# A change to a kernel

A Trainium2 kernel in raw Bass. Each change is traced through the code before it is run; then its result is given, and at the end why.

## The inputs

From the reference program:

~~~python
D_MODEL = 1024
BATCH = 1
SEQ = 256
DEPTH = 1
HEAD_DIM = 64
N_MOBA_HEADS = 6
N_DIFF_HEADS = 6
N_SB_HEADS = 6
DIFF_QK_DIM = HEAD_DIM // 2
MOBA_BLOCK = 256
MOBA_TOPK = 3
MOBA_Q_CHUNK = 64
Q_BLOCK = 128
D_FF = 2816
N_BRANCH = 3
LN_EPS = 1e-5
SUBLN_EPS = 1e-5
MOBA_W = N_MOBA_HEADS * HEAD_DIM
DIFF_QK_W = N_DIFF_HEADS * 2 * DIFF_QK_DIM
DIFF_V_W = N_DIFF_HEADS * HEAD_DIM
SB_W = N_SB_HEADS * HEAD_DIM
IN_SIZES = (MOBA_W, MOBA_W, MOBA_W, DIFF_QK_W, DIFF_QK_W, DIFF_V_W, SB_W, SB_W, SB_W, N_BRANCH * D_MODEL)
N_IN = 3 * MOBA_W + 2 * DIFF_QK_W + DIFF_V_W + 3 * SB_W + N_BRANCH * D_MODEL
F32 = jnp.float32
DEPTH_2 = 2
N_A_LAYERS = DEPTH_2 // 2
N_B_LAYERS = DEPTH_2 - N_A_LAYERS
CONV_WIDTH = 3
N_HEADS = 16
HEAD_DIM_2 = D_MODEL // N_HEADS
N_KV_GROUPS = 4
HEADS_PER_GROUP = N_HEADS // N_KV_GROUPS
CMP_BLOCK = 32
CMP_STRIDE = 16
CMP_HIDDEN = 4 * HEAD_DIM_2
SEL_BLOCK = 64
N_SELECT = 16
WINDOW = 512
N_KV_SLOTS = 6
QUERY_CHUNK = 32
EPS = 1e-6
def setup_inputs(seed=0):
    out = dict(first_inputs(seed))
    for name, value in second_inputs(seed + 1).items():
        if name != "x":
            out[name + "_2"] = value
    return out
def setup_inputs(seed=0):
    import zlib
    import numpy as np
    out = dict(_drawn_inputs(seed))
    spreads = {}
    factors = {'b_gate': 8.0,
     'diff_lambda': 3.325,
     'diff_subln_g': 8.0,
     'ffn_norm_2': 3.505,
     'kv_norm_2': 8.0,
     'cmp_pos_2': 2.876,
     'cmp_b1_2': 41.066,
     'k_norm_2': 8.0,
     'q_norm_2': 8.0}
    for name, (base, spread) in spreads.items():
        noise = np.random.default_rng([zlib.crc32(name.encode()), seed]).standard_normal(out[name].shape)
        drawn = base * np.exp(spread * noise) if base else spread * noise
        out[name] = __import__('jax').numpy.asarray(drawn.astype(out[name].dtype))
    for name, factor in factors.items():
        out[name] = (out[name] * factor).astype(out[name].dtype)
    return out
~~~

## The kernel

This version passes the check below. Parts that the changes do not touch are left out, as marked.

~~~python
from contextlib import ExitStack
import concourse.bass as bass
from concourse import mybir
F32 = mybir.dt.float32
F32R = mybir.dt.float32r
BF16 = mybir.dt.bfloat16
ALU = mybir.AluOpType
ACT = mybir.ActivationFunctionType
AX = mybir.AxisListType
P = 128
D = 1024
KC = D // P
S = 256
NT = S // P
# ... lines 15 to 21 left out
HD = 64
BW = 384
BC = BW // P
# ... lines 25 to 33 left out
GROUPS = 4
PER_GROUP = 4
# ... lines 36 to 45 left out
def two_block_kernel(nc, t, out):
# ... lines 47 to 50 left out
    with ExitStack() as ctx:
        def sb(name, shape, dt=F32):
            return ctx.enter_context(nc.sbuf_tensor(name, shape, dt))
        def sem(name):
            return ctx.enter_context(nc.semaphore(name))
# ... lines 56 to 62 left out
        z_sb = sb("z_sb", [P, NT, D])
# ... lines 64 to 72 left out
        causal = sb("causal", [P, P], BF16)
# ... lines 74 to 76 left out
        ident_b = sb("ident_b", [P, P], BF16)
        cols = sb("cols", [P, 80])
        bank = [ctx.enter_context(nc.psum_tensor(f"bank{i}", [P, 512], F32)) for i in range(8)]
        Y = [[bank[2], bank[3]], [bank[6], bank[7]]]
# ... lines 81 to 99 left out
        k_sel = sb("k_sel", [P, 2, S])
        k_win = sb("k_win", [P, 2, S])
        v_sel = sb("v_sel", [P, NT, S])
        v_win = sb("v_win", [P, NT, S])
# ... lines 104 to 106 left out
        v_cmp = sb("v_cmp", [P, GROUPS, PER_GROUP * HD])
        xc_hi, xc_lo, hid_row, cmp_w2, hid, hid_v, key_sq, key_ms, cmp_bias, kc_sq, kc_ms = layer_memory([
# ... lines 109 to 111 left out
            ("hid_v", [P, 2, GROUPS, PER_GROUP, 32], F32),
# ... lines 113 to 116 left out
        wg, wg_hi, wg_lo, branch_gate, q_ms, qT, sel_p, sel_pT, cmp_p, cmp_pT, cmp_mask, cmp_valid, cmp_row, sel_max, sel_sum, \
            sel_coef, sel_add = layer_memory([
                ("wg", [P, KC, 3 * NQ], F32), ("wg_hi", [P, KC, 3 * NQ], F32R), ("wg_lo", [P, KC, 3 * NQ], F32R),
                ("branch_gate", [P, NT, 3 * NQ], F32), ("q_ms", [P, 2, 2, NQ], F32),
                ("qT", [P, 2, PER_GROUP, S], F32),
# ... lines 122 to 124 left out
                ("sel_max", [P, 2, 8], F32), ("sel_sum", [P, 2, NT, PER_GROUP], F32), ("sel_coef", [P, 2, NT, PER_GROUP], F32),
                ("sel_add", [P, 512], F32)])
        q_n = sel_pT[:].rearrange("p a b c -> p (a b c)")[:, 0:NT * D].rearrange("p (t n c) -> p t n c", t=NT, n=2)
        gate_rows = sel_add[0:3 * NQ, 0:S]
        cmp_l = sel_add[:].rearrange("p (t h n) -> p t h n", t=NT, h=NQ)
# ... lines 130 to 215 left out
        cmp_masked = sem("cmp_masked")
# ... lines 217 to 227 left out
        cmp_exped = sem("cmp_exped")
        cmp_weighted = sem("cmp_weighted")
        cmpT_psum = sem("cmpT_psum")
# ... lines 231 to 236 stand in the diff
        selT_psum = sem("selT_psum")
        selT_act = sem("selT_act")
        selT_dve = sem("selT_dve")
        sel_out = sem("sel_out")
        attended = sem("attended")
# ... lines 242 to 284 left out
        def operand(n):
            return x_sb if n in (0, 1, 2) else z_sb
# ... lines 287 to 298 left out
        def normed_at(n, tt, which=None):
# ... lines 300 to 305 left out
        QKV = {"q, k of moba": ([(0, 256), (256, 256)], 4, 0), "k of moba, q of diff": ([(512, 256), (1152, 256)], 4, 4),
# ... lines 307 to 310 left out
        TILES = [("v of moba, sb",), ("v of diff",), ("q, k of moba",), ("k of moba, q of diff",), ("q, k of diff",),
                 ("gate", MOBA, 0), ("gate", MOBA, 1), ("q, k of sb",), ("branch", MOBA, 0), ("branch", MOBA, 1),
                 ("k, v of sb",), ("gate", DIFF, 0), ("gate", DIFF, 1), ("branch", DIFF, 0), ("branch", DIFF, 1),
                 ("gate", STICK, 0), ("gate", STICK, 1), ("branch", STICK, 0), ("branch", STICK, 1)]
        MIX_SLABS = [(i, kh) for i, what in enumerate(TILES[:16]) for kh in range(1 if what[0] == "branch" else 2)]
# ... lines 316 to 321 left out
        MOBA_GATED = MIX_SLABS.index((TILES.index(("gate", MOBA, 1)), 1))
# ... lines 323 to 337 left out
        def ends(d):
            tile, kh = MIX_SLABS[d]
            return tile if kh == 1 or TILES[tile][0] == "branch" else None
        def branch_slab(b, half):
            return MIX_SLABS.index((TILES.index(("branch", b, half)), 0))
# ... lines 343 to 350 left out
        Q_IN = [[0, 1], [6, 7]]
        Q_T = [[1, 2], [6, 7]]
        SCORES = [[3, 4, 5], [0, 1, 2]]
# ... lines 354 to 359 stand in the diff
            both = t["ffn_w_gate_up_2"][(f - 2) // 2, (f - 2) % 2]
            return both[:, 0:FF], both[:, FF:2 * FF], t["ffn_w_down_2"][(f - 2) // 2, (f - 2) % 2]
        def half_rows(w, kh):
# ... lines 363 to 365 left out
        def width_of(k):
            n = max(m for m in range(len(phases)) if first_slab[m] <= k)
            d = k - first_slab[n]
            narrow = phases[n] == MIXER and d < len(MIX_SLABS) and TILES[MIX_SLABS[d][0]][0] in ("v of diff", "branch")
# ... lines 370 to 372 left out
        def _(sp):
# ... lines 374 to 415 left out
            for n, kind in enumerate(phases):
                s0 = first_slab[n]
                if kind == FFN:
                    gate, up, down = ffn_weights(ffn_number[n])
                    def gate_up(j, kh):
                        def pieces(slot):
                            dst = raw[:, slot, :].rearrange("p (k n) -> p k n", k=4)
                            at = slice(256 * j, 256 * (j + 1))
                            return [(dst[:, :, 0:256], half_rows(gate, kh)[:, :, at]),
# ... lines 425 to 430 left out
                    if n == 0:
                        for at, src in ((CONV_W, t["conv_w_2"][0].rearrange("w (k p) -> (w k) p", p=P)),
                                        (POS, t["cmp_pos_2"].rearrange("a (c q) d -> (a c) (q d)", q=2)),
                                        (CMP_B, t["cmp_b1_2"].rearrange("a (b p) -> (a b) p", p=P))):
                            sp.dma_start(z_sb[at:at + src.shape[0], 0, 0:P], src).then_inc(loaded_rows, 16)
                        for at, src in ((Q_NORM, t["q_norm_2"]), (K_NORM, t["k_norm_2"]), (SUBLN, t["diff_subln_g"])):
                            for twice in range(2):
                                sp.dma_start(z_sb[at:at + src.shape[0], 0, twice * HD:(twice + 1) * HD], src).then_inc(loaded_rows, 16)
                        sp.dma_start(z_sb[:, 1, 0:P], t["diff_lambda"][0].rearrange("a d -> (a d)").partition_broadcast(P)).then_inc(loaded_lam, 16)
# ... lines 440 to 445 left out
                elif kind == MIXER:
                    w = t["w_in"][0]
                    for d, (tile, kh) in enumerate(MIX_SLABS):
# ... lines 449 to 453 left out
                        if what[0] == "gate":
                            c0 = GATE0 + what[1] * D + what[2] * 512
                            load(s0 + d, columns(w, kh, [(c0, 256), (c0 + 256, 256)]))
                        elif what[0] == "branch":
# ... lines 458 to 479 left out
                elif kind == KV:
                    w = t["kv_w_2"]
                    for d, (pair, kh) in enumerate(((1, 0), (1, 1), (2, 0), (0, 0), (0, 1), (2, 1))):
                        load(s0 + d, columns(w, kh, [(512 * pair, 256), (512 * pair + 256, 256)]))
# ... lines 484 to 512 left out
        def _(pool):
# ... lines 514 to 518 left out
            pool.tensor_copy(ident_b[:], ident[:]).then_inc(consts, 1)
# ... lines 520 to 580 left out
        def _(act):
# ... lines 582 to 588 left out
            def split_to(k):
                while highs[0] <= k:
                    split(highs[0])
                    highs[0] += 1
# ... lines 593 to 631 left out
            for n, kind in enumerate(phases):
                s0 = first_slab[n]
                if kind == MIXER:
                    def tile_out(tile):
                        what = TILES[tile]
                        if what[0] in QKV:
                            _, blocks, first = QKV[what[0]]
# ... lines 639 to 787 left out
                if kind == KV:
# ... lines 789 to 795 left out
                    def keys_out(slot, used):
                        v = (v_sel, v_win)[slot]
# ... lines 798 to 833 left out
                if kind == NSA:
                    act.wait_ge(loaded_wg, 16)
                    nc.scalar.activation(wg_hi[:], wg[:], ACT.Copy).then_inc(wg_high, 1)
                    def squares(j, tt):
# ... lines 838 to 841 left out
                        nc.scalar.activation(z_sb[:, tt, 512 * j:512 * (j + 1)], bank[Q_IN[j][tt]][:], ACT.Square).then_inc(q_squared, 1)
# ... lines 843 to 849 left out
                    def exponentials(w):
                        act.wait_ge(sel_neg, w + 1)
                        if w >= 2:
                            act.wait_ge(selT_psum, w - 1)
                            act.wait_ge(sel_weighed, w - 1)
                        for tt in range(NT):
                            for r in range(PER_GROUP):
                                b, at = score_place(tt, r)
                                ins = nc.scalar.activation(sel_p[:, w % 2, b, at], bank[SCORES[w % 2][b]][:, at], ACT.Exp,
                                                           bias=sel_max[:, w % 2, tt * PER_GROUP + r:tt * PER_GROUP + r + 1],
                                                           accum_out=sel_sum[:, w % 2, tt, r:r + 1])
                        ins.then_inc(sel_exped, 1)
                    def transposed_weights(w):
                        act.wait_ge(selT_psum, w + 1)
                        if w >= 2:
                            act.wait_ge(sel_out, w - 1)
                        for b in range(2):
                            ins = nc.scalar.activation(sel_pT[:, w % 2, b, :], bank[SCORES[w % 2][b]][:], ACT.Copy)
                        ins.then_inc(selT_act, 1)
                    exponentials(0)
                    act.wait_ge(gates_out, 1)
# ... lines 871 to 881 stand in the diff
                            .then_inc(cmpT_ready, 1)
# ... lines 883 to 888 stand in the diff
                if kind == FFN:
                    f = ffn_number[n]
                    def hidden(j):
# ... lines 892 to 936 left out
        def _(dve):
# ... lines 938 to 950 left out
            def split_to(k):
                while lows[0] <= k:
                    split(lows[0])
                    lows[0] += 1
            def evacuate_input(index, order=TOKENS_FIRST, first=0):
                for place, (tt, q, src) in enumerate(order, first):
# ... lines 957 to 961 left out
            def add_output(n, tt, factor, y_at):
# ... lines 963 to 965 left out
                for half in range(2):
# ... lines 967 to 971 left out
                    if has_ln(n):
                        ins = nc.vector.scalar_tensor_tensor(out=part, in0=part, scalar=ALPHA / factor, in1=y,
                                                             op0=ALU.mult, op1=ALU.add)
                    else:
                        ins = nc.vector.scalar_tensor_tensor(out=part, in0=y, scalar=factor, in1=part,
                                                             op0=ALU.mult, op1=ALU.add)
# ... lines 978 to 982 left out
            def layer_norm(n, tt, factor):
# ... lines 984 to 988 left out
                nc.vector.tensor_scalar(stats[:, 4 * tt + 2:4 * tt + 3], stats[:, 4 * tt + 1:4 * tt + 2], LN_EPS / factor ** 2, None,
                                        ALU.add).then_inc(spread, 1)
            def layer_norm_apply(n, tt):
# ... lines 992 to 998 left out
                for half, done in enumerate((first_half, normed)):
                    at = slice(half * 512, (half + 1) * 512)
                    nc.vector.scalar_tensor_tensor(out=x_sb[:, tt, at], in0=x_sb[:, tt, at], scalar=rstd, in1=gain[:, 1, at],
                                                   op0=ALU.mult, op1=ALU.add).then_inc(done, 1)
            def rms_norm(n, tt):
                mean = stats[:, 10 + 2 * tt:11 + 2 * tt]
                for half in range(2):
                    dve.wait_ge(squared, 2 * (NT * rms_uses[n] + tt) + half + 1)
                    if half == 0:
                        step(nc.vector.tensor_scalar(mean, stats[:, 8 + tt:9 + tt], 1.0 / D, RMS_EPS, ALU.mult, ALU.add))
                    else:
                        nc.vector.scalar_tensor_tensor(out=mean, in0=stats[:, 14 + tt:15 + tt], scalar=1.0 / D, in1=mean,
                                                       op0=ALU.mult, op1=ALU.add).then_inc(spread, 1)
                dve.wait_ge(rstd_ready, normed_at(n, tt, RMS))
                dve.wait_ge(gain_loaded[2], 16 * (rms_uses[n] + 1))
                for half, done in enumerate((input_half, normed)):
                    at = slice(half * 512, (half + 1) * 512)
                    nc.vector.scalar_tensor_tensor(out=z_sb[:, tt, at], in0=x_sb[:, tt, at], scalar=stats[:, 11 + 2 * tt:12 + 2 * tt],
# ... lines 1017 to 1045 left out
            def small_parameters():
                dve.wait_ge(loaded_lam, 16)
                lf = z_sb[:, 1, 0:P].rearrange("p (a b d) -> p a b d", a=2, b=2)
                dots = z_sb[:, 1, P:P + HD].rearrange("p (a d) -> p a d", a=2)
                step(nc.vector.tensor_tensor(dots, lf[:, :, 0, :], lf[:, :, 1, :], ALU.mult))
                nc.vector.tensor_reduce(lam_col[:, 0:2], dots, AX.X, ALU.add).then_inc(lam_dots, 1)
                dve.wait_ge(lam_exp, 1)
                step(nc.vector.tensor_tensor(lam_col[:, 4:5], lam_col[:, 3:4], lam_col[:, 2:3], ALU.subtract))
                step(nc.vector.tensor_scalar(lam_col[:, 5:6], lam_col[:, 4:5], -LAMBDA_INIT, None, ALU.add))
                step(nc.vector.tensor_scalar(lam_col[:, 6:7], cols[:, SUBLN:SUBLN + 1], 1.0 - LAMBDA_INIT, None, ALU.mult))
            minus_lam, out_gain = lam_col[:, 5:6], lam_col[:, 6:7]
            for n, kind in enumerate(phases):
                s0 = first_slab[n]
                if kind == MIXER:
                    def tile_out(tile):
# ... lines 1061 to 1068 left out
                        elif what[0] == "gate":
# ... lines 1070 to 1075 left out
                            for tt in range(NT):
                                nc.vector.tensor_tensor(gates[:, tt, at], src[tt][:], b_gate[:, b, at], ALU.add).then_inc(gate_sum, 1)
                            dve.wait_ge(gate_sum, 4 * b + 2 * half + 2)
                            nc.vector.engine_nop().then_inc(pair_read[tile % 2], 2)
                        elif what[0] == "branch":
# ... lines 1081 to 1083 left out
                            for tt in range(NT):
# ... lines 1085 to 1088 left out
                                else:
                                    dve.wait_ge(merged, 4 * b)
                                    step(nc.vector.tensor_tensor(gates[:, tt, at], gates[:, tt, at], src[tt][:], ALU.mult))
                                    nc.vector.tensor_tensor(y, y, gates[:, tt, at], ALU.add).then_inc(merged, 1)
# ... lines 1093 to 1144 left out
                    def pair_spread(p):
                        dve.wait_ge(o_sums, p - BC + 1)
                        nc.vector.tensor_scalar(ms_of[p % 2], bank[7][:, S:2 * S], 1.0 / HD, SUBLN_EPS, ALU.mult, ALU.add).then_inc(o_spread, 1)
# ... lines 1148 to 1203 left out
                    tile_out(TILES.index(("branch", STICK, 0)))
                    split_to(s0 + 34)
                    tile_out(TILES.index(("gate", STICK, 1)))
                    evacuate_input(inputs_before(n) + 1, MERGED_FIRST[0:2])
                    tile_out(TILES.index(("branch", STICK, 1)))
# ... lines 1209 to 1211 left out
                if kind == CONV:
                    nc.vector.memset(conv_v[:, :, 0:2], 0.0)
                    split_to(s0 + 7)
                    for j in range(4):
# ... lines 1216 to 1222 left out
                        for k in (2 * j, 2 * j + 1):
# ... lines 1224 to 1226 left out
                            for tap in (1, 0):
                                step(nc.vector.scalar_tensor_tensor(out=a, in0=conv_v[:, k, tap:tap + S], scalar=w[tap],
                                                                    in1=a, op0=ALU.mult, op1=ALU.add))
# ... lines 1230 to 1239 left out
                if kind == KV:
# ... lines 1241 to 1259 left out
                    def keys_spread(slot):
                        dve.wait_ge(key_squared, NT * (slot + 1))
                        ms = key_ms[:, slot, 0, :]
                        step(nc.vector.tensor_reduce(ms, key_sq[:, slot, :, :].rearrange("p t (g d) -> p (t g) d", g=GROUPS), AX.X, ALU.add))
                        nc.vector.tensor_scalar(ms, ms, 1.0 / HD, RMS_EPS, ALU.mult, ALU.add).then_inc(key_spread, 1)
                    def keys_norm(slot):
                        dve.wait_ge(key_rstd, slot + 1)
                        dve.wait_ge(values_ready, NT * (slot + 1))
                        for tt in range(NT):
                            each = key_ms[:, slot, 1, tt * GROUPS:(tt + 1) * GROUPS].unsqueeze(2).to_broadcast([P, GROUPS, HD])
                            src = bank[2 * slot + tt][:, 0:S]
                            ins = nc.vector.tensor_tensor(key_n[:, slot, tt, :].rearrange("p (g d) -> p g d", g=GROUPS),
                                                          src.rearrange("p (g d) -> p g d", g=GROUPS), each, ALU.mult)
# ... lines 1273 to 1291 left out
                    for kv in range(2):
                        split_to(s0 + 11 + kv)
                        dve.wait_ge(hidT_psum, kv + 1)
                        for hb in range(2):
                            c0 = CMP_B + 2 * kv + hb
                            ins = nc.vector.tensor_tensor(cmp_bias[:, kv, hb:hb + 1], hidden_of(kv, hb)[:, GROUPS * 16:GROUPS * 16 + 1],
                                                          cols[:, c0:c0 + 1], ALU.add)
                        ins.then_inc(bias_ready, 1)
                    dve.wait_ge(hid_ready, 4)
                    for hb in range(2):
                        for r in range(PER_GROUP):
# ... lines 1303 to 1306 left out
                    nc.vector.tensor_scalar(kc_ms[:, 1:2], kc_ms[:, 0:1], 1.0 / HD, RMS_EPS, ALU.mult, ALU.add).then_inc(kc_spread, 1)
                    dve.wait_ge(cmp_psum, 2)
                    for r in range(PER_GROUP):
# ... lines 1310 to 1316 left out
                if kind == NSA:
                    dve.wait_ge(wg_high, 1)
                    nc.vector.tensor_tensor(wg_lo[:], wg[:], wg_hi[:].bitcast(F32), ALU.subtract).then_inc(wg_ready, 1)
                    def queries_spread(j, tt):
                        dve.wait_ge(q_squared, NT * j + tt + 1)
                        ms = q_ms[:, j, 0, 8 * tt:8 * (tt + 1)]
                        step(nc.vector.tensor_reduce(ms, z_sb[:, tt, 512 * j:512 * (j + 1)].rearrange("p (h d) -> p h d", h=8), AX.X, ALU.add))
                        nc.vector.tensor_scalar(ms, ms, 1.0 / HD, RMS_EPS, ALU.mult, ALU.add).then_inc(q_spread, 1)
                    def queries_norm(j, tt):
                        dve.wait_ge(q_rstd, NT * j + tt + 1)
                        for gp in range(2):
                            at = 256 * gp
                            each = q_ms[:, j, 1, 8 * tt + 4 * gp:8 * tt + 4 * gp + 4].unsqueeze(2).to_broadcast([P, PER_GROUP, HD])
                            ins = nc.vector.tensor_tensor(q_n[:, tt, j, :].rearrange("p (r g d) -> p r g d", r=PER_GROUP, g=2)[:, :, gp, :],
                                                          bank[Q_IN[j][tt]][:, at:at + 256].rearrange("p (r d) -> p r d", r=PER_GROUP),
                                                          each, ALU.mult)
# ... lines 1333 to 1341 left out
                    queries_spread(1, 0)
                    split_to(s0 + 4)
                    queries_out(0, 0)
# ... lines 1345 to 1351 stand in the diff
                        return x.unsqueeze(3).to_broadcast([P, NT, NQ, 16])
                    def row_maxima(w):
                        dve.wait_ge(sel_scored, w + 1)
                        if w >= 2:
                            dve.wait_ge(sel_exped, w - 1)
                        for b in range(3):
                            heads = 4 if b == 0 else 2
                            to = sel_max[:, w % 2, 0:4] if b == 0 else sel_max[:, w % 2, 2 + 2 * b:4 + 2 * b]
                            ins = nc.vector.tensor_reduce(to, bank[SCORES[w % 2][b]][:].rearrange("p (r m) -> p r m", r=heads), AX.X, ALU.max)
                        step(ins)
                        nc.vector.tensor_scalar(sel_max[:, w % 2, :], sel_max[:, w % 2, :], -1.0, None, ALU.mult).then_inc(sel_neg, 1)
                    def transposed_weights(w):
                        dve.wait_ge(selT_psum, w + 1)
                        if w >= 2:
# ... lines 1366 to 1394 stand in the diff
                    dve.wait_ge(gates_psum, 1)
                    nc.vector.tensor_copy(gate_rows, bank[2][0:3 * NQ, 0:S]).then_inc(gate_rows_out, 1)
                    queries_out(1, 0)
                    dve.wait_ge(gatesT_psum, 1)
# ... lines 1399 to 1405 stand in the diff
                    row_maxima(1)
                    transposed_weights(0)
                    weigh(0)
                    top, total = cmp_row[:, 0, :, :], cmp_row[:, 1, :, :]
                    def masked(j):
                        dve.wait_ge(cmp_scored, j + 1)
                        for gp in range(2):
                            for tt in range(NT):
                                o = cmp_l[:, tt, :, :].rearrange("p (j g r) n -> p j g r n", j=2, g=2)[:, j, gp, :, :]
                                src = bank[6 + j][:, tt * S:(tt + 1) * S].rearrange("p (j r g n) -> p j r g n", j=2, r=PER_GROUP, g=2)[:, j, :, gp, :]
                                mask = cmp_mask[:, tt, :].unsqueeze(1).to_broadcast([P, PER_GROUP, 16])
                                ins = nc.vector.tensor_tensor(o, src, mask, ALU.add)
                        ins.then_inc(cmp_masked, 1)
# ... lines 1419 to 1429 stand in the diff
                    step(nc.vector.tensor_reduce(total, cmp_l, AX.X, ALU.add))
                    step(nc.vector.reciprocal(total, total))
                    dve.wait_ge(branch_gates, 1)
                    gate = branch_gate[:].rearrange("p t (h c) -> p t h c", c=3)[:, :, :, 0]
                    step(nc.vector.tensor_tensor(total, total, gate, ALU.mult))
                    step(nc.vector.tensor_tensor(cmp_l, cmp_l, per_query(cmp_valid), ALU.mult))
                    nc.vector.tensor_tensor(cmp_p[:, :, :, 0:16], cmp_l, per_head(total), ALU.mult).then_inc(cmp_weighted, 1)
                    row_maxima(3)
                    transposed_weights(2)
# ... lines 1439 to 1452 stand in the diff
                        transposed_weights(w)
                        if w == 3:
                            add_unit(1)
# ... lines 1456 to 1461 stand in the diff
                    add_unit(UNITS - 1)
                    evacuate_input(inputs_before(n) + 1, HALVES_FIRST[2:4], 2)
                    boundary(n, 1.0, s0 + 8)
                if kind == FFN:
# ... lines 1466 to 1472 left out
                    def feature_tile(j):
                        done = joined_before[n] + j - token_tiles(n)
                        split_to(s0 + 2 * j + LEAD)
                        for fb in range(4):
                            part, joined = ((silu, gate_joined), (h, up_joined))[fb // 2]
                            dve.wait_ge(low_half, 4 * done + fb + 1)
                            ins = nc.vector.tensor_tensor(part[:, fb % 2, :], FEATURES[j % 2][fb][:, 0:S], part[:, fb % 2, :], ALU.add)
# ... lines 1480 to 1502 left out
                    def keys_out(slot, b):
                        dve.wait_ge(keyT_psum, slot + 1)
                        nc.vector.tensor_scalar((k_sel, k_win)[slot][:].rearrange("p b m -> p (b m)"), bank[b][:],
# ... lines 1506 to 1527 left out
        def _(pe):
            def product(o, x_hi, x_lo, wh, wl, first, last_one, shared=False):
                nc.tensor.matmul(o, x_lo, wh, start=first, stop=False, skip_group_check=shared)
                nc.tensor.matmul(o, x_hi, wl, start=False, stop=False, skip_group_check=shared)
                return nc.tensor.matmul(o, x_hi, wh, start=False, stop=last_one, skip_group_check=shared)
# ... lines 1533 to 1547 left out
            def project(n, s0, slabs, lhs_hi, lhs_lo, ready, second_free=None, behind_first=None):
                def part(d, tiles, known=False, between=None, halves=range(2)):
                    hi, lo = slab_view((s0 + d) % SLOTS, 2, D)
                    each = [(c, slice(tt * P, (tt + 1) * P), slice(half * 512, (half + 1) * 512), Y[tt][half][:])
# ... lines 1552 to 1554 left out
                    for c, toks, at, o in each:
                        nc.tensor.matmul(o, lhs_hi[:, 2 * d + c, toks], hi[:, c, at], start=d == 0 and c == 0, stop=False,
                                         skip_group_check=True)
                    for i, (c, toks, at, o) in enumerate(each):
                        if between and i == len(each) // 2:
                            between()
                        nc.tensor.matmul(o, lhs_lo[:, 2 * d + c, toks], hi[:, c, at], start=False, stop=False, skip_group_check=True)
                    if not known:
                        pe.wait_ge(low_ready, s0 + d + 1)
                    for c, toks, at, o in each:
                        ins = nc.tensor.matmul(o, lhs_hi[:, 2 * d + c, toks], lo[:, c, at], start=False, stop=d == slabs - 1 and c == 1,
                                               skip_group_check=True)
                    return ins
                first = slabs - tail(n)
                for d in range(first):
# ... lines 1570 to 1579 left out
                for tt in range(NT):
                    for d in range(first, slabs):
# ... lines 1582 to 1595 left out
            def feature_slab(k, kh, banks, blocks):
                hi, lo = slab_view(k % SLOTS, 4, 512)
                pe.wait_ge(high_ready, k + 1)
                for c in range(4):
                    for fb in range(blocks):
                        at, o = slice(fb * P, (fb + 1) * P), banks[fb // 2][:, (fb % 2) * S:(fb % 2 + 1) * S]
                        nc.tensor.matmul(o, hi[:, c, at], xT_hi[:, 4 * kh + c, :], start=kh == 0 and c == 0 and fb % 2 == 0, stop=False,
                                         skip_group_check=True)
                        nc.tensor.matmul(o, hi[:, c, at], xT_lo[:, 4 * kh + c, :], start=False, stop=False, skip_group_check=True)
                pe.wait_ge(low_ready, k + 1)
                for c in range(4):
                    for fb in range(blocks):
                        at, o = slice(fb * P, (fb + 1) * P), banks[fb // 2][:, (fb % 2) * S:(fb % 2 + 1) * S]
                        ins = nc.tensor.matmul(o, lo[:, c, at], xT_hi[:, 4 * kh + c, :], start=False, stop=kh == 1 and c == 3,
                                               skip_group_check=True)
# ... lines 1611 to 1618 left out
            def slab_high(k, kh, width, at, dst, shared=False, tiles=range(NT), between=None):
                hi, lo = slab_view(k % SLOTS, 4, width)
                each = [(c, tt, slice(tt * P, (tt + 1) * P)) for c in range(4) for tt in tiles]
                pe.wait_ge(high_ready, k + 1)
                for c, tt, toks in each:
                    nc.tensor.matmul(dst(tt), xT_hi[:, 4 * kh + c, toks], hi[:, c, at], start=kh == 0 and c == 0 and not (shared and tt),
                                     stop=False, skip_group_check=True)
# ... lines 1626 to 1671 left out
            def first_products(tt, chunks, lows):
                toks, (hi, lo) = slice(tt * P, (tt + 1) * P), slab_view(0, 4, 512)
                for x, w in [(xT_hi, lo)] if lows else [(xT_hi, hi), (xT_lo, hi)]:
                    for c in chunks:
                        ins = nc.tensor.matmul(bank[tt][:], x[:, c, toks], w[:, c, :], start=x is xT_hi and not lows and c == 0, stop=False,
                                               skip_group_check=True)
# ... lines 1678 to 1694 left out
            for n, kind in enumerate(phases):
                s0 = first_slab[n]
                if kind == FFN:
# ... lines 1698 to 1790 left out
                    for j in range(1, 3):
# ... lines 1792 to 1798 left out
                        if n == 0 and j == 1:
                            pe.wait_ge(loaded_rows, 16 * 9)
                            nc.tensor.transpose(bank[7][:, 0:ROWS], z_sb[0:ROWS, 0, 0:P], ident[0:ROWS, 0:ROWS]).then_inc(cols_psum, 1)
# ... lines 1802 to 1805 left out
                if kind == MIXER:
                    def slab(d, tokens=range(NT)):
                        tile, kh = MIX_SLABS[d]
                        what, k, banks = TILES[tile], s0 + d, pair_of(tile)
# ... lines 1810 to 1822 left out
                        else:
                            spans, blocks, _ = QKV[what[0]]
# ... lines 1825 to 1836 left out
                    def scores(u):
# ... lines 1838 to 1840 left out
                        for m in range(2 if b == DIFF else 1):
# ... lines 1842 to 1844 left out
                            q, key = qk[rows_at, 2 * BC * b + hd // 2, :], qk[rows_at, 2 * BC * b + BC + hd // 2, :]
# ... lines 1846 to 1856 left out
                    def transpose_weights(u):
                        side = 0 if u // HEADS == DIFF else u % 2
                        pe.wait_ge(prob_ready, u + 1)
                        if u > 0:
                            pe.wait_ge(probT_ready, u)
                        for i in range(3):
                            ins = nc.tensor.transpose(bank[6][:, i * P:(i + 1) * P], prob[:, side, i * P:(i + 1) * P], ident[:])
                        ins.then_inc(probT_psum, 1)
# ... lines 1865 to 1918 left out
                    transpose_input(z_sb, MERGED_FIRST[0:2])
                    slab(ROUND[-1][-1])
                    def second_half():
                        pe.wait_ge(merged, 12)
                        transpose_input(z_sb, MERGED_FIRST[2:4])
# ... lines 1924 to 1982 left out
                if kind == NSA:
# ... lines 1984 to 2017 left out
                    queries_at(1, 0, 1)
                    transpose_queries(0)
                    queries_at(1, 1, 1)
# ... lines 2021 to 2042 stand in the diff
                        for b in range(3):
                            for i in range(4):
                                at = slice(i * P, (i + 1) * P)
# ... lines 2046 to 2052 stand in the diff
                            pe.wait_ge(attended, w - 1)
                        for tt in range(NT):
# ... lines 2055 to 2060 stand in the diff
                        ins.then_inc(sel_out, 1)
                    pe.wait_ge(qT_ready, 2)
                    pe.wait_ge(consts, 2)
                    def compressed_scores(j):
                        pe.wait_ge(qT_ready, 2 * j + 2)
                        for tt in range(NT):
                            for r in range(PER_GROUP):
                                at = tt * S + (j * PER_GROUP + r) * 32
                                ins = nc.tensor.matmul(bank[6 + j][:, at:at + 32], qT[:, j, r, tt * P:(tt + 1) * P], k_cmp[:, j, :], start=True, stop=True)
                        ins.then_inc(cmp_scored, 1)
                    def compressed_out(tt):
                        for g in range(GROUPS):
                            o = bank[CMP_OUT[g // 2]][:, (g % 2) * S:(g % 2 + 1) * S]
# ... lines 2074 to 2078 left out
                    transpose_gates_back()
                    pe.wait_ge(gates_out, 1)
                    scores(1)
                    transpose_weights(0)
# ... lines 2083 to 2091 stand in the diff
                    pe.wait_ge(attended, 1)
                    for tt in range(NT):
                        for g in range(GROUPS):
                            p = cmp_p[:, tt, PER_GROUP * g:PER_GROUP * (g + 1), :].rearrange("p r n -> p (r n)")
                            ins = nc.tensor.transpose(bank[CMP_OUT[tt]][:, g * P:(g + 1) * P], p, ident[:])
# ... lines 2097 to 2116 left out
                    pe.wait_ge(attended, UNITS // 2)
                    transpose_input(z_sb, HALVES_FIRST[0:2])
                    outputs(UNITS - 1)
                    project(n, s0 + 4, KC // 2, xT_hi, xT_lo, lambda d: pe.wait_ge(xT_ready, first_input + (2 if d < 2 else 4)),
                            second_free=lambda: pe.wait_ge(attended, UNITS),
                            behind_first=lambda: transpose_input(z_sb, HALVES_FIRST[2:4]))
# ... lines 2123 to 2141 left out
~~~

## The check

Each version is built for the chip and then run in the instruction-level simulator with its race detector on. The run must end, and the outputs must be finite and agree with the reference within bounds. A version can fail by a data race, a semaphore race, a deadlock, NaN or inf, wrong values, a read of memory that it has not written, or a refusal by the build. The simulator fills memory that was never written with NaN and refuses most reads of bytes that still belong to an earlier tile.

## Change 1, to the kernel above

~~~diff
--- before.py
+++ after.py
@@ -231,6 +231,7 @@
         cmpT_ready = sem("cmpT_ready")
         cmp_out = sem("cmp_out")
         sel_scored = sem("sel_scored")
+        sel_even = sem("sel_even")
         sel_neg = sem("sel_neg")
         sel_exped = sem("sel_exped")
         sel_weighed = sem("sel_weighed")
@@ -354,6 +355,13 @@
         CMP_OUT = [6, 7]
         def score_place(tt, r):
             return (0, slice(r * P, (r + 1) * P)) if tt == 0 else (1 + r // 2, slice((r % 2) * S, (r % 2 + 1) * S))
+        def heads_of(w):
+            pair, rest = w // 4, (w // 2) % 2
+            return [(2 * pair + i // 2, 2 * rest + i % 2) for i in range(PER_GROUP)]
+        def unit_columns(x, w):
+            pair, rest = w // 4, (w // 2) % 2
+            return x[:, :, 512 * pair:512 * (pair + 1)].rearrange("p t (g r n) -> p t g r n", g=2, r=2)[:, :, :, rest, :]
+        SCORE_ORDER = [(0, 0), (1, 2), (0, 1), (1, 3), (0, 2), (1, 0), (0, 3), (1, 1)]
         def ffn_weights(f):
             if f < 2:
                 return t["ffn_w_gate"][0, f], t["ffn_w_up"][0, f], t["ffn_w_down"][0, f]
@@ -871,11 +879,10 @@
                     nc.scalar.activation(branch_gate[:], branch_gate[:], ACT.Exp, scale=-1.0).then_inc(gates_exped, 1)
                     transposed_weights(0)
                     exponentials(1)
-                    split_to(s0 + 7)
+                    transposed_weights(1)
                     exponentials(2)
                     act.wait_ge(cmp_shifted, 1)
                     nc.scalar.activation(cmp_l, cmp_l, ACT.Exp).then_inc(cmp_exped, 1)
-                    transposed_weights(1)
                     for tt in range(NT):
                         act.wait_ge(cmpT_psum, tt + 1)
                         nc.scalar.activation(cmp_pT[:, tt, :, :].rearrange("p g m -> p (g m)"), bank[CMP_OUT[tt]][:], ACT.Copy)\
@@ -883,6 +890,8 @@
                     transposed_weights(2)
                     for w in range(3, UNITS):
                         exponentials(w)
+                        if w == 3:
+                            split_to(s0 + 7)
                         transposed_weights(w)
                     evacuate_input(inputs_before(n) + 1, HALVES_FIRST)
                     boundary(n)
@@ -1345,7 +1354,6 @@
                     queries_out(0, 1)
                     queries_norm(1, 0)
                     queries_spread(1, 1)
-                    split_to(s0 + 5)
                     def per_query(x):
                         return x[:].unsqueeze(2).to_broadcast([P, NT, NQ, 16])
                     def per_head(x):
@@ -1366,29 +1374,31 @@
                             dve.wait_ge(sel_out, w - 1)
                         nc.vector.tensor_copy(sel_pT[:, w % 2, 2, :], bank[SCORES[w % 2][2]][:]).then_inc(selT_dve, 1)
                     def weigh(w):
-                        g, branch = w // 2, 1 + w % 2
+                        pair, rest, branch = w // 4, (w // 2) % 2, 1 + w % 2
                         dve.wait_ge(sel_exped, w + 1)
                         dve.wait_ge(branch_gates, 1)
                         step(nc.vector.reciprocal(sel_sum[:, w % 2, :, :], sel_sum[:, w % 2, :, :]))
-                        gate = branch_gate[:].rearrange("p t (h c) -> p t h c", c=3)[:, :, PER_GROUP * g:PER_GROUP * (g + 1), branch]
-                        nc.vector.tensor_tensor(sel_coef[:, w % 2, :, :], sel_sum[:, w % 2, :, :], gate, ALU.mult).then_inc(sel_weighed, 1)
+                        gate = branch_gate[:].rearrange("p t (q g e r c) -> p t q g e r c", q=2, g=2, e=2, c=3)[:, :, pair, :, rest, :, branch]
+                        nc.vector.tensor_tensor(sel_coef[:, w % 2, :, :].rearrange("p t (g r) -> p t g r", g=2),
+                                                sel_sum[:, w % 2, :, :].rearrange("p t (g r) -> p t g r", g=2), gate, ALU.mult).then_inc(sel_weighed, 1)
                     def add_unit(w):
-                        g = w // 2
                         dve.wait_ge(sel_weighed, w + 1)
                         dve.wait_ge(sel_out, w + 1)
-                        each = sel_coef[:, w % 2, :, :].rearrange("p t r -> p (t r)").unsqueeze(2).to_broadcast([P, NT * PER_GROUP, HD])
+                        z_w = unit_columns(z_sb[:], w)
                         if w == 0:
                             for tt in range(NT):
-                                at = slice(tt * PER_GROUP, (tt + 1) * PER_GROUP)
-                                ins = nc.vector.tensor_tensor(z_sb[:, tt, 0:S].rearrange("p (r d) -> p r d", d=HD),
-                                                              bank[6][:].rearrange("p (r d) -> p r d", d=HD)[:, at, :], each[:, at, :], ALU.mult)
+                                for i in (0, 2):
+                                    at = slice(tt * PER_GROUP + i, tt * PER_GROUP + i + 2)
+                                    each = sel_coef[:, 0, tt, i:i + 2].unsqueeze(2).to_broadcast([P, 2, HD])
+                                    ins = nc.vector.tensor_tensor(z_w[:, tt, i // 2, :].rearrange("p (r d) -> p r d", d=HD),
+                                                                  bank[6][:].rearrange("p (r d) -> p r d", d=HD)[:, at, :], each, ALU.mult)
                             ins.then_inc(attended, 1)
                             dve.wait_ge(attended, 1)
                             return
+                        each = sel_coef[:, w % 2, :, :].rearrange("p t r -> p (t r)").unsqueeze(2).to_broadcast([P, NT * PER_GROUP, HD])
                         step(nc.vector.tensor_tensor(sel_add[:].rearrange("p (r d) -> p r d", d=HD),
                                                      bank[6 + w % 2][:].rearrange("p (r d) -> p r d", d=HD), each, ALU.mult))
-                        zg = z_sb[:, :, 256 * g:256 * (g + 1)]
-                        nc.vector.tensor_tensor(zg, zg, sel_add[:].rearrange("p (t n) -> p t n", t=NT), ALU.add).then_inc(attended, 1)
+                        nc.vector.tensor_tensor(z_w, z_w, sel_add[:].rearrange("p (t g n) -> p t g n", t=NT, g=2), ALU.add).then_inc(attended, 1)
                         dve.wait_ge(attended, w + 1)
                     row_maxima(0)
                     queries_norm(1, 1)
@@ -1399,7 +1409,6 @@
                     gate_of = branch_gate[:].rearrange("p t n -> p (t n)")
                     nc.vector.tensor_copy(gate_of, bank[2][:, S:S + NT * 3 * NQ]).then_inc(gates_out, 1)
                     queries_out(1, 1)
-                    split_to(s0 + 6)
                     dve.wait_ge(gates_exped, 1)
                     step(nc.vector.tensor_scalar(gate_of, gate_of, 1.0, None, ALU.add))
                     nc.vector.reciprocal(gate_of, gate_of).then_inc(branch_gates, 1)
@@ -1419,11 +1428,11 @@
                     dve.wait_ge(cmp_masks, 1)
                     masked(0)
                     row_maxima(2)
+                    transposed_weights(1)
                     masked(1)
                     dve.wait_ge(cmp_masked, 2)
                     step(nc.vector.tensor_reduce(top, cmp_l, AX.X, ALU.max))
                     nc.vector.tensor_tensor(cmp_l, cmp_l, per_head(top), ALU.subtract).then_inc(cmp_shifted, 1)
-                    transposed_weights(1)
                     weigh(1)
                     add_unit(0)
                     dve.wait_ge(cmp_exped, 1)
@@ -1439,14 +1448,15 @@
                     weigh(2)
                     def add_compressed(tt):
                         dve.wait_ge(cmp_out, tt + 1)
-                        nc.vector.tensor_tensor(z_sb[:, tt, 0:S], bank[CMP_OUT[0]][:, 0:S], z_sb[:, tt, 0:S], ALU.add)
-                        nc.vector.tensor_copy(z_sb[:, tt, S:2 * S], bank[CMP_OUT[0]][:, S:2 * S])
+                        first = bank[CMP_OUT[0]][:].rearrange("p (g r n) -> p g r n", g=2, r=2)
+                        z_of = z_sb[:, tt, 0:2 * S].rearrange("p (g r n) -> p g r n", g=2, r=2)
+                        nc.vector.tensor_tensor(z_of[:, :, 0, :], first[:, :, 0, :], z_of[:, :, 0, :], ALU.add)
+                        nc.vector.tensor_copy(z_of[:, :, 1, :], first[:, :, 1, :])
                         nc.vector.tensor_copy(z_sb[:, tt, 2 * S:4 * S], bank[CMP_OUT[1]][:]).then_inc(cmp_added, 1)
                     add_compressed(0)
                     add_compressed(1)
                     dve.wait_ge(cmp_added, NT)
                     row_maxima(4)
-                    split_to(s0 + 7)
                     for w in range(3, UNITS):
                         if w == UNITS - 1:
                             add_unit(w - 1)
@@ -1456,6 +1466,7 @@
                         weigh(w)
                         if w < UNITS - 1:
                             add_unit(w - 1)
+                            split_to(s0 + w + 2)
                         if w + 2 < UNITS:
                             row_maxima(w + 2)
                     evacuate_input(inputs_before(n) + 1, HALVES_FIRST[0:2])
@@ -2021,22 +2032,24 @@
                     def query(g, r, tt):
                         return qT[HD * (g % 2):HD * (g % 2 + 1), g // 2, r, tt * P:(tt + 1) * P]
                     def scores(w):
-                        g, keys = w // 2, (k_sel, k_win)[w % 2]
-                        key = keys[HD * (g % 2):HD * (g % 2 + 1), g // 2, :]
+                        keys, heads = (k_sel, k_win)[w % 2], heads_of(w)
                         if w >= 2:
                             pe.wait_ge(selT_act, w - 1)
                             pe.wait_ge(selT_dve, w - 1)
                         banks = [bank[i] for i in SCORES[w % 2]]
                         for b in range(3):
-                            heads = 4 if b == 0 else 2
-                            o = banks[b][:].rearrange("p (r m) -> p r m", r=heads)[:, :, (S - P) * (b > 0):]
-                            nc.tensor.matmul(o, ident_b[:], causal[:].unsqueeze(1).to_broadcast([P, heads, P]), start=True, stop=False,
+                            blocks = 4 if b == 0 else 2
+                            o = banks[b][:].rearrange("p (r m) -> p r m", r=blocks)[:, :, (S - P) * (b > 0):]
+                            nc.tensor.matmul(o, ident_b[:], causal[:].unsqueeze(1).to_broadcast([P, blocks, P]), start=True, stop=False,
                                              skip_group_check=True)
-                        for tt in range(NT):
-                            for r in range(PER_GROUP):
-                                b, at = score_place(tt, r)
-                                ins = nc.tensor.matmul(banks[b][:, at], query(g, r, tt), key[:, 0:P * (tt + 1)], start=False, stop=True,
-                                                       skip_group_check=True)
+                        for tt, i in SCORE_ORDER:
+                            (g, r), (b, at) = heads[i], score_place(tt, i)
+                            key = keys[HD * (g % 2):HD * (g % 2 + 1), g // 2, 0:P * (tt + 1)]
+                            if (tt, i) == (0, 2):
+                                pe.wait_ge(sel_even, w + 1)
+                            ins = nc.tensor.matmul(banks[b][:, at], query(g, r, tt), key, start=False, stop=True, skip_group_check=True)
+                            if (tt, i) == (0, 1):
+                                ins.then_inc(sel_even, 1)
                         ins.then_inc(sel_scored, 1)
                     def transpose_weights(w):
                         pe.wait_ge(sel_exped, w + 1)
@@ -2046,7 +2059,7 @@
                                 ins = nc.tensor.transpose(bank[SCORES[w % 2][b]][:, at], sel_p[:, w % 2, b, at], ident[:])
                         ins.then_inc(selT_psum, 1)
                     def outputs(w):
-                        g, values = w // 2, (v_sel, v_win)[w % 2]
+                        values, heads = (v_sel, v_win)[w % 2], heads_of(w)
                         pe.wait_ge(selT_act, w + 1)
                         pe.wait_ge(selT_dve, w + 1)
                         if w >= 2:
@@ -2055,6 +2068,7 @@
                             for r in range(PER_GROUP):
                                 b, at = score_place(tt, r)
                                 o = bank[6 + w % 2][:, (tt * PER_GROUP + r) * HD:(tt * PER_GROUP + r + 1) * HD]
+                                g = heads[r][0]
                                 for key_tile in range(tt + 1):
                                     p = sel_pT[:, w % 2, b, at.start + key_tile * P:at.start + (key_tile + 1) * P]
                                     ins = nc.tensor.matmul(o, p, values[:, key_tile, g * HD:(g + 1) * HD], start=key_tile == 0, stop=key_tile == tt)
@@ -2083,9 +2097,9 @@
                     pe.wait_ge(qT_ready, 4)
                     compressed_scores(0)
                     scores(2)
+                    transpose_weights(1)
                     compressed_scores(1)
-                    transpose_weights(1)
-                    pe.wait_ge(cmp_masked, 2)
+                    pe.wait_ge(cmp_masked, 1)
                     outputs(0)
                     scores(3)
                     pe.wait_ge(cmp_weighted, 1)
~~~

### Trace

**Step 1. The hunks, in order.**
- A new semaphore `sel_even`.
- New `heads_of`, `unit_columns` and `SCORE_ORDER`.
- ACT: `transposed_weights(1)` moves ahead of `exponentials(2)`, and `split_to(s0 + 7)` moves to w == 3.
- DVE: `split_to(s0 + 5)` is removed.
- DVE `weigh` and `add_unit`: new head mapping over `sel_sum`, `sel_coef`, `z_sb` and banks 6 and 7.
- DVE: `split_to(s0 + 6)` is removed.
- DVE: `transposed_weights(1)` moves before `masked(1)`.
- DVE `add_compressed`: new column split, and the `split_to(s0 + 7)` after it is removed.
- DVE loop: adds `split_to(s0 + w + 2)`.
- PE `scores`: new order and a self-wait on `sel_even`. `outputs` takes g per head.
- PE: `transpose_weights(1)` goes before `compressed_scores(1)`, and the wait on `cmp_masked` drops from 2 to 1.

**Step 2. Head mapping.** For w = 0, pair 0 and rest 0 give `heads_of` = (0,0),(0,1),(1,0),(1,1). For w = 3 (rest 1) it gives (0,2),(0,3),(1,2),(1,3). For w = 7 it gives (2,2),(2,3),(3,2),(3,3). The gate view splits 16 heads as q2 g2 e2 r2, so its head is 8q+4g+2e+r. With `[pair, :, rest, :]` that is 4(2·pair+g)+2·rest+r, the same head. `unit_columns` gives column 512·pair+256g+128·rest+n, and head (g, r) begins at 256g+64r, so it agrees. At w = 0, i = 2, tt = 1, the slice `at` is 6:8, and the destination is `z_w[:, 1, 1, :]`, 128 wide. The shapes agree.

**Step 3. Are the z columns written before they are accumulated into?** Unit 0 writes rest 0 of groups 0 and 1. Unit 1 adds to the same columns. `add_compressed` adds `first[:, :, 0, :]` there, copies `first[:, :, 1, :]` into rest 1, and copies 2S:4S whole. `add_unit(2)` first runs in the loop at w = 3, after `dve.wait_ge(cmp_added, NT)`. Every column is therefore seeded before its add. The input transposes of the first half wait for `attended` at `UNITS // 2` = 4, and units 0 to 3 are exactly pair 0.

**Step 4. Row tiles in a PSUM bank.** The Trainium skill's PSUM page says two row tiles must not write one bank at once. Even g uses partitions 0-63 and odd g uses 64-127. Bank index 0 takes (0,0) and (0,1), both even, then (0,2) and (0,3), both odd. Index 1 takes only even heads (1,0) and (1,1), and index 2 only odd heads (1,2) and (1,3). The single mixed bank is split by `pe.wait_ge(sel_even, w + 1)`, whose increment rides on the even matmul (0,1), issued before the wait. The self-wait is satisfiable, and only one increment per unit feeds it. The causal matmul spans all rows and is issued first. Its `start=True` is the only clear in each bank.

**Step 5. Does `cmp_masked` at 1 free enough?** `outputs(0)` writes bank 6. `masked(0)` reads `bank[6 + 0]` and its last instruction increments to 1. Bank 7 is read by `masked(1)`. The next PE write to bank 7 that is shown is the `cmp_p` transposes, behind `cmp_weighted`, which DVE raises after its own wait for `cmp_masked` at 2. Bank 7 is covered.

**Step 6. The middle order, looked at for a cycle.** PE runs `scores(2)`, which needs `selT_act` and `selT_dve` at 1, then `transpose_weights(1)`, which needs `sel_exped` 2. ACT supplies that from `row_maxima(1)`, already past on DVE. ACT's `transposed_weights(1)` needs `selT_psum` 2. DVE's needs the same, and sits after `masked(0)` and `row_maxima(2)`, both fed by earlier PE work. `compressed_scores(1)` follows, then `masked(1)`. `scores(3)` needs `selT_act` 2, which is available. `add_unit(0)` needs `sel_out` 1 from `outputs(0)`, which needs `cmp_masked` 1 besides `selT_act` and `selT_dve` at 1, already met for `scores(2)`. No cycle appears.

The second half of `sel_pT` overlaps the tail of `q_n`. The early ACT write of it waits on `selT_psum` 2, and PE gives that after `pe.wait_ge(qT_ready, 4)`, by which time the queries have been transposed. That overlap is ordered.

**Step 7. The moved splits.** The unit index in `heads_of` runs over 16 heads / 4 × 2 branches, so `UNITS` is 8. The DVE loop is `for w in range(3, UNITS)`, and the guard `w < UNITS - 1` admits w = 3, 4, 5, 6. `split_to(s0 + w + 2)` then asks for:
- w = 3: s0+5
- w = 4: s0+6
- w = 5: s0+7
- w = 6: s0+8

The removed calls ended at s0+7, while this ends at s0+8. The output projection is `project(n, s0 + 4, KC // 2, ...)`, slabs s0+4 to s0+7, so s0+8 is the first slab of the next phase.

**Step 8. Who makes the high part of s0+8?** ACT's helper is `while highs[0] <= k: split(highs[0])`, and its last call in this phase before the boundary is `split_to(s0 + 7)` at w == 3. After the unit loop ACT runs `evacuate_input(inputs_before(n) + 1, HALVES_FIRST)` and then `boundary(n)`. The DVE split computes the low part from the high one, as `wg_lo` does from `wg_hi` behind `wg_high`. The body of DVE `split` is left out, but a low part cannot be right without that wait.

ACT reaches s0+8 only after evacuating all four HALVES_FIRST pieces. The last two are transposed by PE in `project`, whose `transpose_input(z_sb, HALVES_FIRST[2:4])` comes after `outputs(UNITS - 1)`, and `second_free` there waits for `attended` at 8.

**Step 9. The ring followed by hand.** At w = 6 DVE has done `add_unit(5)`, so `attended` is 6, and it stops in split(s0+8). Not yet issued on DVE are `transposed_weights(7)` (`selT_dve` = 8) and `add_unit(6)` and `add_unit(7)`. PE stops in `outputs(7)` at `pe.wait_ge(selT_dve, 8)`. ACT finishes `transposed_weights(7)` and stops in `evacuate_input` for PE's transposes. The high part of s0+8 is never made, and all three engines wait on each other.

The slot gives a second possible edge. Slab s0+8 goes to `(s0+8) % SLOTS`. If `SLOTS` is 4 (its value is left out), that is s0+4's slot, which PE first reads in `project`, also behind `outputs(7)`.

**Step 10. The earlier splits.** At w = 3, 4 and 5 ACT has split to s0+7 after `exponentials(3)`, which needs `sel_neg` 4 from a `row_maxima(3)` already issued. These trips clear. Only the trip at w = 6 asks for too much.

**Step 11. Weighing.** The mapping, the row-tile guard, the bank reuse and the reordered middle hold on the printed lines. The one fault is the last trip of `split_to(s0 + w + 2)`, which does not depend on timing. What stays unseen is the split body and any ACT split of s0+8 hidden before the boundary, and the latter would make the printed `split_to(s0 + 7)` pointless. The forecast is a deadlock in the NSA phase at w = 6.

Verdict before the run: it deadlocks (chance of passing: 10 in 100).

### Result

The version deadlocked.

~~~text
DeadlockException: Deadlock detected!
simulate(): machine quiescent with 20 timeline(s) still parked — deadlock:
  core 0 I-1015: parked on SemWait { wait: SyncWait { sync_type: semaphore, id: 224, ant_name: Some("spread"), wait_mode: sem_ge_imm, wait_value: Some(19), wait_reg: None }, receive_overhead_ns: 35 }
  core 0 I-13707: parked on SemWait { wait: SyncWait { sync_type: semaphore, id: 210, ant_name: Some("selT_dve"), wait_mode: sem_ge_imm, wait_value: Some(8), wait_reg: None }, receive_overhead_ns: 12 }
  core 0 I-2613: parked on SemWait { wait: SyncWait { sync_type: semaphore, id: 227, ant_name: Some("xT_psum"), wait_mode: sem_ge_imm, wait_value: Some(43), wait_reg: None }, receive_overhead_ns: 8 }
[cut]
~~~

## Trying a fix

Step 9 found it: `selT_dve` 8 is PE in `outputs(7)`; `xT_psum` 43, three past ten inputs of four pieces, is likely ACT in `evacuate_input`. `spread` 19 likely waits downstream; DVE's own entry lies in the cut. The repair tried here keeps the loop's splits at s0+7 or below.

~~~diff
--- before.py
+++ after.py
@@ -1467,5 +1467,6 @@
                         if w < UNITS - 1:
                             add_unit(w - 1)
-                            split_to(s0 + w + 2)
+                            if w < UNITS - 2:
+                                split_to(s0 + w + 2)
                         if w + 2 < UNITS:
                             row_maxima(w + 2)
~~~

The loop now splits s0+5, s0+6 and s0+7 at w = 3, 4 and 5, all made high by ACT by the end of its `split_to(s0 + 7)`. At w = 6 DVE goes on to `row_maxima` or the next trip, so `selT_dve` reaches 8. Slab s0+8 is left to `boundary(n, 1.0, s0 + 8)`, as before the change. The stalled run never finished the final unit and never tested the projection or the output values, where a hidden race could remain; the traced mapping makes that unlikely. Chance of passing: 88 in 100.

The patched version passed the check.

The pass confirms that stopping the loop's splits at s0+7 ends the deadlock; the patched version was not run on a chip. The patch cures the fault and gives up only the early split of s0+8. The forecast's "or" is wrong at w = 6: `if w + 2 < UNITS` is then false, so no `row_maxima` runs. That `boundary` splits s0+8, and that each input has four `xT_psum` counts, are guesses at left-out lines.

## Why change 1 failed

The deciding rule comes from the code: a queue runs in order, and a wait must not need an increment that lies behind it, directly or through other engines. Before the change the last split that is printed for DVE in this phase, `split_to(s0 + 7)`, stood ahead of the unit loop and named only a slab of this projection. A chip would hang as well: the Trainium skill's page on debugging hangs names an unsatisfiable set of semaphore waits as a cause.

The trace in hindsight. The forecast was right. Step 7 decided it by running the guard to w = 6 and reaching s0+8, and step 9 named the PE wait exactly.

Steps 8 and 9 rested on the left-out body of the DVE `split`, and the slot edge on a guessed `SLOTS`. The failing run does not show whether the missing high half or the slab's load stopped DVE. The pass of the patched version, which keeps the rest of the change, settles for the simulator the doubts closed in steps 2 to 6 and step 10.

To carry over. When a call that prepares weight slabs ahead is moved into a loop over units, compute its argument on the last admitted trip. For each slab that it names, and first of all for one of the next phase, check whether the other engines produce that slab only after work that this queue still owes them.
